# A change to a kernel

A Trainium2 kernel in raw Bass. Each change is traced through the code before it is run; then its result is given, and at the end why.

## The inputs

From the reference program:

~~~python
D_MODEL = 1024
BATCH = 1
SEQ = 128
DEPTH = 2
DEC_BATCH = 1
DEC_SEQ = 256
PAST_LEN = 128
GRID_W = 64
N_ATTN_LAYERS = (DEPTH + 1) // 2
N_FOURIER_LAYERS = DEPTH // 2
HEAD_DIM = 64
ATTN_WIDTH = D_MODEL // 2
N_HEADS = ATTN_WIDTH // HEAD_DIM
N_KV_HEADS = N_HEADS // 4
KV_GROUPS = N_HEADS // N_KV_HEADS
KV_WIDTH = N_KV_HEADS * HEAD_DIM
WINDOW = 128
Q_BLOCK = 128
POOL_WINDOWS = (2, 4, 8, 16)
POOL_GROUPS = len(POOL_WINDOWS)
POOL_WIDTH = D_MODEL // 2
POOL_GROUP_DIM = POOL_WIDTH // POOL_GROUPS
MIX_IN_A = ATTN_WIDTH + 2 * KV_WIDTH + POOL_WIDTH
MIX_OUT_A = ATTN_WIDTH + POOL_WIDTH
FOURIER_GROUPS = 4
FOURIER_WIDTH = D_MODEL
FOURIER_GROUP_DIM = FOURIER_WIDTH // FOURIER_GROUPS
N_EXPERT_GROUPS = 4
EXPERTS_PER_GROUP = 4
N_EXPERTS = N_EXPERT_GROUPS * EXPERTS_PER_GROUP
TOP_K = 2
D_EXPERT = D_MODEL // 2
ROPE_THETA = 10000.0
EPS = 1e-6
NEG = -1e30
kernel_name = "hybrid_dit_window_pool_fourier_hmoe_step"
~~~

The reference program's inputs, by name, type and shape:

~~~text
x_prompt: float32 [1, 128, 1024]
x_sample: float32 [1, 256, 1024]
cache_k: float32 [1, 1, 128, 2, 64]
cache_v: float32 [1, 1, 128, 2, 64]
c: float32 [1, 1024]
c_ctx: float32 [1024]
ada_w: float32 [2, 1024, 6144]
ada_b: float32 [2, 6144]
norm_mix: float32 [2, 1024]
norm_ffn: float32 [2, 1024]
a_w_in: float32 [1, 1024, 1280]
a_q_norm: float32 [1, 64]
a_k_norm: float32 [1, 64]
a_sink: float32 [1, 8]
pool_w: float32 [1, 4, 128, 128]
pool_scale: float32 [1, 512]
a_w_out: float32 [1, 1024, 1024]
f_w_in: float32 [1, 1024, 1024]
f_w_out: float32 [1, 1024, 1024]
router_g_w: float32 [2, 1024, 4]
router_g_b: float32 [2, 4]
router_e_w: float32 [2, 1024, 16]
router_e_b: float32 [2, 16]
moe_w1: float32 [2, 16, 1024, 512]
moe_w3: float32 [2, 16, 1024, 512]
moe_w2: float32 [2, 16, 512, 1024]
~~~

## The kernel

This version passes the check below. Parts that the changes do not touch are left out, as marked.

~~~python
from contextlib import ExitStack
import concourse.bass as bass
from concourse import mybir
import numpy as np
F32 = mybir.dt.float32
BF16 = mybir.dt.bfloat16
I32 = mybir.dt.int32
ALU = mybir.AluOpType
ACT = mybir.ActivationFunctionType
AX = mybir.AxisListType
P = 128
D = 1024
KT = D // P
L = 2
SEQ = 128
DEC = 256
TOK = SEQ + DEC
NT = TOK // P
# ... lines 19 to 25 left out
NPG = 4
# ... lines 27 to 34 left out
FG = 4
FD = D // FG
HALF = 512
BLK = 64
PAIRS = 2 * TOK
NPAIR = NE // 2
NOV = (PAIRS - NE) // BLK
NTHR = -(-TOK // BLK) - 1
EPS = 1e-6
GRID_W = 64
WINDOW = 128
LOWEST = -3.0e38
# ... lines 47 to 53 stand in the diff
MIX_GATE = [ADA.index((l, 4)) for l in range(L)]
LAST_GATE = [ADA.index((l, 10)) for l in range(L)]
def constant_columns():
    out = {}
    p = np.arange(P)
    out["ident"] = np.eye(P)
# ... lines 60 to 63 left out
    rows = {
        "iota": np.arange(2 * BLK),
        "eps": [EPS],
        "desc": np.arange(NG, 0, -1),
        "limit": BLK * np.arange(1, NTHR + 1),
        "tri": (np.arange(NE)[None, :] < np.arange(NE)[:, None]).astype(float).ravel(),
        "jrow": np.arange(NOV),
        "first": BLK * np.arange(NE),
        "shift": BLK * NE - BLK - BLK * np.arange(NE),
# ... lines 73 to 76 left out
def attention_columns():
# ... lines 78 to 93 left out
    def band(T, w):
        t = np.arange(T)
        lo, hi = np.clip(t - w // 2, 0, T), np.clip(t + w // 2, 0, T)
        s = np.arange(T)[:, None]
        m = ((s >= lo) & (s < hi)) / (hi - lo).astype(float) - np.eye(T)
# ... lines 99 to 101 left out
    out["band_lat"] = lat.reshape(NPG, 2, P, DEC).transpose(2, 0, 1, 3).reshape(P, -1)
    return out
FH = FD // 2
FEATURE_SLOTS = np.arange(FH)
FREQ_SLOTS = np.concatenate([np.arange(0, FH, 2), np.arange(1, FH, 2)])
def slot_order(slots):
    partners = np.where(slots == 0, FH, FD - slots)
    return np.concatenate([g * FD + np.concatenate([slots, partners]) for g in range(FG)])
def fourier_columns():
# ... lines 111 to 117 left out
    middle = np.cos(np.pi * FEATURE_SLOTS)[:, None] * FD ** -0.5
    of_differences = np.zeros((FH, FH // 2))
    of_differences[0, :] = FD ** -0.5
    out["sums"] = np.concatenate([middle, of_sums], 1)
# ... lines 122 to 139 left out
class Turns:
    def __init__(self, banks):
        self.banks, self.at, self.filled = banks, 0, 0
        self.emptied = {"act": 0, "dve": 0}
        self.last = {}
        self.of = {}
    def fill(self, key, who, bank=None):
        if bank is None:
            bank = self.banks[self.at % len(self.banks)]
            self.at += 1
        self.filled += 1
        before = None
        if bank in self.last:
            _, _, who0, k0, _ = self.of[self.last[bank]]
            assert k0 is not None
            before = (who0, k0)
        self.of[key] = [bank, self.filled, who, None, before]
        self.last[bank] = key
    def empty(self, key):
        who = self.of[key][2]
        self.emptied[who] += 1
        self.of[key][3] = self.emptied[who]
    def add(self, key, who, bank=None):
        self.fill(key, who, bank)
        self.empty(key)
    def all_free(self):
        self.at = 0
        self.last = {}
def plan():
    t = Turns(list(range(7)))
    marks = {}
    def ada_product(n):
        t.add(("ada", n), "act")
# ... lines 173 to 178 left out
    def ada(n0, n1):
        for n in range(n0, n1):
            ada_product(n)
            if n > n0:
                ada_read(n - 1)
        ada_read(n1 - 1)
# ... lines 185 to 189 left out
        for hh in range(2):
# ... lines 191 to 212 left out
    for n in range(3):
        ada_product(n)
        if n > 0:
            ada_read(n - 1)
    norm(0, 0, 1, step=t.fill)
    ada_product(3)
    ada_read(2)
    ada_read(3)
    for i in range(2):
        for q in range(2):
            t.empty(("norm", 0, i, q))
    norm(0, 2)
    for c in range(len(W_IN_COLS)):
        for i in range(NT):
            t.add(("z", c, i), "act" if i % 2 or c == 2 else "dve")
    for g in range(NPG):
        t.add(("pool", g), "act")
        if g > 0:
            t.add(("pooled", g - 1), "act")
    t.add(("pooled", NPG - 1), "act")
    ada(4, 7)
# ... lines 234 to 239 left out
    def values(i, half):
        for n in range(4 * half, 4 * half + 4):
            t.add(("PT", i, n), "act")
        if half:
            t.add(("oT", i), "dve", bank=7)
    scores(0, 0)
    scores(0, 1)
    ada(7, 9)
    scores(1, 0)
    ada_product(9)
# ... lines 250 to 252 left out
    ada_product(10)
# ... lines 254 to 256 left out
    ada(11, 13)
    values(1, 0)
    ada_product(13)
    scores(2, 1)
    ada_read(13)
    ada(14, 16)
    values(1, 1)
    ada_product(16)
    values(2, 0)
    ada_read(16)
    ada_product(17)
# ... lines 268 to 273 left out
    ada_product(20)
    norm(2, 0)
    ada_product(21)
    norm(2, 1, 2)
    ada_read(20)
# ... lines 279 to 290 stand in the diff
    return t.of, marks
def build(nc, x_prompt, x_sample, cache_k, cache_v, c, c_ctx, ada_w, ada_b, norm_mix, norm_ffn,
          a_w_in, a_q_norm, a_k_norm, a_sink, pool_w, pool_scale, a_w_out, f_w_in, f_w_out,
          router_g_w, router_g_b, router_e_w, router_e_b, moe_w1, moe_w3, moe_w2,
          const, att_const, four_const, y_prompt, y_sample, new_k, new_v):
    turn, marks = plan()
# ... lines 297 to 300 left out
    for n in W_IN_COLS:
# ... lines 302 to 320 left out
    R_MIX, R_FFN, R_CCTX, R_C, R_PS = 0, L * KT, 2 * L * KT, 2 * L * KT + KT, 2 * L * KT + 2 * KT
    N_ROWS = R_PS + NPG
    N_BROWS = L * 6 * KT
    ctx = ExitStack()
    with ctx:
        def sb(name, shape, dt=F32):
            return ctx.enter_context(nc.sbuf_tensor(name, shape, dt))
        def sem(name):
            return ctx.enter_context(nc.semaphore(name))
# ... lines 330 to 332 left out
        T = sb("T", [P, KT, TOK])
        Z = sb("Z", [P, 7424])
# ... lines 335 to 337 left out
        before_bf, ones_bf = (sb(f"{k}_bf", [P, P], BF16)[:, :] for k in ("before", "ones"))
# ... lines 339 to 345 left out
        cond = sb("cond", [P, KT, 32])
        mcol = sb("mcol", [P, L, 6, KT, 2])
        router_w = sb("router_w", [P, L, KT, 32])
# ... lines 349 to 352 left out
        pool_ws = sb("pool_ws", [P, NPG, P])
# ... lines 354 to 366 left out
        PC = sb("PC", [P, NH, P])
        pooled = PC[:, 0:6, :].rearrange("p a n -> p (a n)").rearrange("p (b n) -> p b n", b=2)
# ... lines 369 to 386 left out
        uT = hflat.rearrange("p (c n) -> p c n", c=KT)
        VW = 2 * FH + 1
# ... lines 389 to 396 left out
        xT = zone(2 * KT * B2).rearrange("p (b k s) -> p b k s", b=2, k=KT)
# ... lines 398 to 448 left out
        banks = [ctx.enter_context(nc.psum_tensor(f"bank{i}", [P, HALF], F32)) for i in range(8)]
        psU, psT = banks[0:2]
        psC = psU
        psX, psD, psK = banks[2:4], banks[4:6], banks[6:8]
        arrived = [sem(f"arrived{i}") for i in range(NS)]
        small_in = sem("small_in")
        params_in = sem("params_in")
        x_in = sem("x_in")
        special_in = sem("special_in")
        special_free = sem("special_free")
        full = sem("full")
        act_emptied = sem("act_emptied")
        dve_emptied = sem("dve_emptied")
        emptied = {"act": act_emptied, "dve": dve_emptied}
        cond_rows = sem("cond_rows")
        cols_ready = sem("cols_ready")
        zeroed = sem("zeroed")
        normed = sem("normed")
        affine_ready = sem("affine_ready")
        rms_ready = sem("rms_ready")
        qk_squares = sem("qk_squares")
        qk_sums = sem("qk_sums")
        qk_rms_ready = sem("qk_rms_ready")
        qk_ready = sem("qk_ready")
        kv_out_ready = sem("kv_out_ready")
        p_max = sem("p_max")
        p_exp = sem("p_exp")
        p_ready = sem("p_ready")
        pv_done = sem("pv_done")
        x_ready = sem("x_ready")
        g_shifted = sem("g_shifted")
# ... lines 480 to 485 stand in the diff
        kv_out_done = sem("kv_out_done")
        steps = ("sel_ready",
                 "weighted",
                 "gathered",
                 "x_cols",
# ... lines 491 to 501 left out
        pairs = [{k: sem(f"{k}_{l}") for k in steps} for l in range(L)]
        overs = [{k: sem(f"over_{k}_{l}") for k in steps + ("weights", "done")} for l in range(L)]
        block = ctx.enter_context(nc.Block())
        def last_use(n):
            for l in range(L):
                q = n - n_exp[l]
                if 0 <= q < 3 * NE:
                    p, m = q // 6, q % 6
                    if m < 4:
                        return pairs[l]["up_full"], 2 * p + m // 2 + 1
                    return pairs[l]["down_full"], p + 1
            for m in range(len(ADA)):
                if ada_at(m) == n:
                    return full, turn[("ada", m)][1]
            for first, keys in ((N_WIN, [("z", c, NT - 1) for c in range(len(W_IN_COLS))]),
                                (N_WOUT, [("out", 0, c, NT - 1) for c in range(2)]),
                                (N_FIN, [("uT", 4 * c + 3) for c in range(2)]),
                                (N_FOUT, [("out", 1, c, NT - 1) for c in range(2)])):
                if first <= n < first + len(keys):
                    return full, turn[keys[n - first]][1]
        def read_turn(n):
            return turn[("gate", n, 1) if ADA[n][1] in GATE_CHUNKS else ("adaT", n)]
        def stage_bank(key, e):
            bank, n, who, k, before = turn[key]
            taken[who] += 1
            assert k == taken[who], "an engine empties its banks in the plan's order"
            e.wait_ge(full, n)
            return banks[bank]
# ... lines 530 to 535 left out
        def _(sp):
            def weights(n, src):
                if n >= NS:
                    sp.wait_ge(*last_use(n - NS))
                w = src.shape[2]
                dst = ring[:, n % NS, 0:KT * w].rearrange("p (k n) -> p k n", k=KT)
                sp.dma_start(dst, src).then_inc(arrived[n % NS], 16)
            by_chunk = lambda a: a.rearrange("(k p) -> k p", p=P)
            for l in range(L):
                small_load(sp, rows[R_MIX + l * KT:R_MIX + (l + 1) * KT, :], by_chunk(norm_mix[l]), small_in)
                small_load(sp, rows[R_FFN + l * KT:R_FFN + (l + 1) * KT, :], by_chunk(norm_ffn[l]), small_in)
            small_load(sp, rows[R_CCTX:R_CCTX + KT, :], by_chunk(c_ctx), small_in)
            small_load(sp, rows[R_C:R_C + KT, :], by_chunk(c[0]), small_in)
            small_load(sp, rows[R_PS:R_PS + NPG, :], by_chunk(pool_scale[0]), small_in)
            small_load(sp, brows[:, :], ada_b.rearrange("l (k p) -> (l k) p", p=P), small_in)
# ... lines 551 to 556 stand in the diff
                    for n, src in enumerate(before1):
                        weights(N_MIX1 + n, src)
                def expert(e, k, w):
                    n = n0 + k
                    kk = KT if k < 4 else FC
                    dst = ring[:, n % NS, :].rearrange("p (k n) -> p k n", k=kk)
                    sp.dma_start(dst, w[l, bass.ds(e, 1), :, :].rearrange("a (k p) n -> p (a k) n", p=P))\
                      .then_inc(arrived[n % NS], 16)
                items = [(0, moe_w1), (0, moe_w3), (1, moe_w1), (1, moe_w3), (0, moe_w2), (1, moe_w2)]
                for k, (u, w) in enumerate(items):
                    sp.wait_ge(*last_use(n0 + k - NS))
                    expert(u, k, w)
                with sp.Fori(1, NPAIR - 1) as i:
                    for k, (u, w) in enumerate(items):
                        if k < 4:
                            sp.wait_ge(s["up_full"], i * 2 + (k // 2 - 1))
                        else:
                            sp.wait_ge(s["down_full"], i)
                        expert(i * 2 + u, k, w)
                for k, (u, w) in enumerate(items[:5]):
                    if k < 4:
                        sp.wait_ge(s["up_full"], 2 * (NPAIR - 1) + k // 2 - 1)
                    else:
                        sp.wait_ge(s["down_full"], NPAIR - 1)
# ... lines 581 to 583 left out
                sp.dma_start(dst[:, 0:FC // 2], src[:, 0:FC // 2]).then_inc(arrived[(n0 + 5) % NS], 16)
                sp.dma_start(dst[:, FC // 2:], src[:, FC // 2:]).then_inc(late_half, 16)
                sp.wait_ge(plan_ready, l + 1)
                blocks = sp.value_load(plan_i[0:1, NOV:NOV + 1], min_val=0, max_val=NOV)
                with sp.If(blocks > 0):
                    with sp.Fori(0, NOV) as j:
                        with sp.If(j < blocks):
                            sp.wait_ge(s["down_full"], NPAIR)
                            sp.wait_ge(o["done"], j + 1)
                            ex = sp.value_load(plan_i[0:1, bass.ds(j, 1)], min_val=0, max_val=NE - 1)
                            for m, w in enumerate((moe_w1, moe_w3, moe_w2)):
                                kk = KT if m < 2 else FC
                                dst = ring[:, m, :].rearrange("p (k n) -> p k n", k=kk)
                                sp.dma_start(dst, w[l, bass.ds(ex, 1), :, :].rearrange("a (k p) n -> p (a k) n", p=P))\
                                  .then_inc(o["weights"], 16)
                sp.wait_ge(o["done"], blocks + 1)
            for i in range(NT):
                sp.wait_ge(x_ready, 3 * NT + i + 1)
                dst = y_prompt[0] if i == 0 else y_sample[0, (i - 1) * P:i * P, :]
                sp.dma_start(dst, x[:, i, :]).then_inc(out_done, 16)
            sp.wait_ge(out_done, 16 * NT)
            sp.wait_ge(kv_out_done, 32)
        @block.gpsimd
        def _(gp):
            gp.memset(router_w[:, :, :, :], 0.0)
            gp.memset(cond[:, :, :], 0.0).then_inc(zeroed, 1)
            gp.wait_ge(kv_out_ready, 1)
            gp.dma_start(new_k[0, 0].rearrange("s h d -> s (h d)"), qk[:, 0, AW:QKW]).then_inc(kv_out_done, 16)
            gp.dma_start(new_v[0, 0].rearrange("s h d -> s (h d)"), z[:, 0, AW + KVW:AW + 2 * KVW]).then_inc(kv_out_done, 16)
            for l in range(L):
                last = turn[("tokens", l, NT - 1, 1)]
                gp.wait_ge(full, last[1])
# ... lines 616 to 623 stand in the diff
                small_load(act, router_w[:, l, :, NG:NG + NE], router_e_w[l].rearrange("(k p) n -> p k n", p=P), params_in)
                small_load(act, router_b[:, l, 0:NG], router_g_b[l:l + 1, :].to_broadcast([P, NG]), params_in)
                small_load(act, router_b[:, l, NG:], router_e_b[l:l + 1, :].to_broadcast([P, NE]), params_in)
            small_load(act, sink_in[:, :], a_sink[0:1, :].to_broadcast([P, NH]), params_in)
            small_load(act, qk_gain[:, 0, :], a_q_norm[0:1, :].to_broadcast([P, HD]), params_in)
            small_load(act, qk_gain[:, 1, :], a_k_norm[0:1, :].to_broadcast([P, HD]), params_in)
# ... lines 630 to 633 left out
            def emptied_inc(ins):
                ins.then_inc(act_emptied, 1)
            def rms(s, t):
# ... lines 637 to 639 left out
                act.drain()
                act.activation(stat[:, 1, t:t + 1], stat[:, 0, t:t + 1], ACT.Sqrt, scale=1.0 / D, bias=con("eps"))\
                   .then_inc(rms_ready, 1)
            def ada_product(n):
                b = stage_bank(("ada", n), act)
                if n >= 2:
                    act.wait_ge(full, read_turn(n - 2)[1])
                emptied_inc(act.activation(ada_row[:, n % 2, :], b[:, :], ACT.Copy))
            def ada_read(n):
                l, cc = ADA[n]
                if cc in GATE_CHUNKS:
                    s = 2 * l + (cc >= 10)
                    if s > 0:
                        act.wait_ge(x_ready, NT * s)
                    for k in range(2):
                        b = stage_bank(("gate", n, k), act)
                        emptied_inc(act.activation(gate_b[:, k, HALF * (cc % 2):HALF * (cc % 2 + 1)], b[:, :], ACT.Copy))
            def ada(n0, n1):
                for n in range(n0, n1):
                    ada_product(n)
                    if n > n0:
                        ada_read(n - 1)
                ada_read(n1 - 1)
            def affine(s, t):
                l, f = s // 2, s % 2
                act.wait_ge(affine_ready, s + 1)
                b = stage_bank(("norm", s, t, 0), act)
                c = min(t, 1)
                for k in range(4):
                    last = act.activation(T[:, k, t * P:(t + 1) * P], b[:, k * P:(k + 1) * P], ACT.Identity,
                                          scale=mcol[:, l, 3 * f + 1, k, c:c + 1], bias=mcol[:, l, 3 * f, k, c:c + 1])
                emptied_inc(last)
            def norm_ffn_act(l):
# ... lines 673 to 678 left out
                ada_product(LAST_GATE[l])
                affine(s, 2)
            def exps(i, half):
                act.wait_ge(p_max, 2 * i + half + 1)
                w = SEQ if i == 0 else TOK
# ... lines 684 to 688 left out
            def turned(i, half):
                w = SEQ if i == 0 else TOK
                for n in range(4 * half, 4 * half + 4):
                    b = stage_bank(("PT", i, n), act)
                    if NH * i + n >= 4:
                        act.wait_ge(pv_done, (NH * i + n) // 2 - 1)
# ... lines 695 to 704 stand in the diff
                if turn[("z", cc, i)][2] == "act":
                    b = stage_bank(("z", cc, i), act)
                    w, a = W_IN_COLS[cc], sum(W_IN_COLS[:cc])
                    emptied_inc(act.activation(z[:, i, a:a + w], b[:, 0:w], ACT.Copy))
            for cc in range(2):
                for i in range(NT):
                    z_copy(cc, i)
            act.wait_ge(dve_emptied, turn[("z", 1, 2)][3])
            act.wait_ge(act_emptied, turn[("z", 1, 1)][3])
# ... lines 714 to 718 left out
            for g in range(NPG + 1):
                if g < NPG:
                    b = stage_bank(("pool", g), act)
                    if g >= 2:
                        act.wait_ge(full, turn[("pooled", g - 2)][1])
                    emptied_inc(act.activation(pooled[:, g % 2, :], b[:, 0:TOK], ACT.Copy))
                if g > 0:
                    b = stage_bank(("pooled", g - 1), act)
                    emptied_inc(act.activation(T[:, 4 + g - 1, :], b[:, 0:TOK], ACT.Identity,
                                               scale=colv[:, R_PS + g - 1:R_PS + g]))
            ada(4, 7)
            for cc in range(NH // 2):
                b = stage_bank(("qT", cc), act)
                emptied_inc(act.activation(qT[:, cc, :], b[:, 0:TOK], ACT.Copy))
            b = stage_bank("kT", act)
            emptied_inc(act.activation(kT, b[:, 0:TOK + PAST], ACT.Copy))
            exps(0, 0)
            exps(0, 1)
            ada(7, 9)
            ada_product(9)
            turned(0, 0)
            exps(1, 0)
            ada_product(10)
            turned(0, 1)
            exps(1, 1)
            ada(11, 13)
            turned(1, 0)
            exps(2, 0)
            ada_product(13)
            ada(14, 16)
            turned(1, 1)
            exps(2, 1)
            ada_product(16)
            turned(2, 0)
            ada_product(17)
            turned(2, 1)
            def tokens(l, i):
                for hh in range(2):
                    b = stage_bank(("tokens", l, i, hh), act)
                    emptied_inc(act.activation(h[:, i, HALF * hh:HALF * (hh + 1)], b[:, :], ACT.Copy))
            def moe(l):
                def up_copy(s, e, u):
                    act.wait_ge(s["up_full"], e + 1)
                    act.activation(up_s[:, u, :], psU[:, :], ACT.Copy).then_inc(s["up_out"], 1)
                def silu(s, e):
                    act.wait_ge(s["mid_full"], e + 1)
                    mid = psT[:, :].rearrange("p (k s) -> p k s", k=FC)
                    act.activation(sil, mid[:, :, 0:BLK], ACT.Silu).then_inc(s["silu_out"], 1)
                def comb_copy(s, p, b, w):
                    act.wait_ge(s["comb_full"], p + 1)
                    act.activation(Cs[0:w, b, :], psC[0:w, 0:TOK], ACT.Copy).then_inc(s["comb_out"], 1)
                def down_copy(s, p, w):
                    act.wait_ge(s["down_full"], p + 1)
                    out = ys if s is pairs[l] else ys_over
                    for hh in range(2):
                        last = act.activation(out[0:w, HALF * hh:HALF * (hh + 1)], psD[hh][0:w, :], ACT.Copy)
                    last.then_inc(s["down_out"], 1)
                def pair(p, b):
                    for u in range(2):
                        up_copy(pairs[l], p * 2 + u, u)
# ... lines 779 to 784 stand in the diff
                act.wait_ge(plan_ready, l + 1)
                blocks = act.value_load(plan_i[0:1, NOV:NOV + 1], min_val=0, max_val=NOV)
                with act.If(blocks > 0):
                    with act.Fori(0, NOV) as j:
                        with act.If(j < blocks):
                            up_copy(overs[l], j, 0)
                            silu(overs[l], j)
                            comb_copy(overs[l], j, 0, BLK)
                            down_copy(overs[l], j, BLK)
            for l in range(L):
                if l == 1:
                    rms(2, 0)
                    ada_product(20)
# ... lines 798 to 800 left out
                    ada_product(21)
                    affine(2, 1)
                    affine(2, 2)
                    ada_read(20)
                    ada_read(21)
# ... lines 806 to 824 stand in the diff
                emptied_inc(act.activation(lrow, b[:, 0:TOK], ACT.Copy))
                tokens(l, 1)
                tokens(l, 2)
                n = LAST_GATE[l]
                ada_product(n + 1)
# ... lines 830 to 839 left out
        def _(dve):
            def settle():
                dve.drain()
            def emptied_inc(ins):
                ins.then_inc(dve_emptied, 1)
# ... lines 845 to 851 left out
            def affine(s, t):
                l, f = s // 2, s % 2
                b = stage_bank(("norm", s, t, 1), dve)
                c = min(t, 1)
                for k in range(4):
                    last = dve.tensor_scalar(T[:, 4 + k, t * P:(t + 1) * P], b[:, k * P:(k + 1) * P],
                                             mcol[:, l, 3 * f + 1, 4 + k, c:c + 1], mcol[:, l, 3 * f, 4 + k, c:c + 1],
                                             ALU.mult, ALU.add)
                emptied_inc(last)
            def ada_read(n):
                l, cc = ADA[n]
                if cc in GATE_CHUNKS:
                    return
                b = stage_bank(("adaT", n), dve)
                src = b[:, :].rearrange("p (s q r) -> p s r q", s=4, q=4)[:, :, 0:2, :]
                k0 = 4 * (cc % 2)
                emptied_inc(dve.tensor_reduce(mcol[:, l, cc // 2, k0:k0 + 4, :], src, AX.X, ALU.add))
                if cc in (3, 9):
                    f = cc // 6
                    settle()
                    bias = bcol[:, (6 * l + 3 * f) * KT:(6 * l + 3 * f + 2) * KT]
                    m = mcol[:, l, 3 * f:3 * f + 2].rearrange("p v k c -> p (v k) c")
                    dve.tensor_tensor(m, m, bias.unsqueeze(2).to_broadcast([P, 2 * KT, 2]), ALU.add)
                    settle()
                    r = (R_MIX, R_FFN)[f]
                    gain = colv[:, r + l * KT:r + (l + 1) * KT].unsqueeze(2).to_broadcast([P, KT, 2])
# ... lines 878 to 880 left out
            def ada(n0, n1):
                for n in range(n0, n1):
                    ada_read(n)
            def gated_add(l):
                dve.wait_ge(act_emptied, turn[("gate", MIX_GATE[l] + 1, 1)][3])
                for hh in range(2):
                    for i in range(NT):
                        b = stage_bank(("out", l, hh, i), dve)
                        cs = slice(HALF * hh, HALF * (hh + 1))
                        n = NT * hh + i
                        gated = scratch[:, HALF * (n % 2):HALF * (n % 2 + 1)]
                        emptied_inc(dve.tensor_tensor(gated, b[:, :], gate_b[:, min(i, 1), cs], ALU.mult))
# ... lines 893 to 929 left out
            def route(l):
# ... lines 931 to 980 left out
                one_hot(pairs[l], 2 * BLK)
# ... lines 982 to 998 left out
                dve.scalar_tensor_tensor(off, ovb, float(BLK), con("shift"), ALU.mult, ALU.add)
# ... lines 1000 to 1003 left out
                dve.tensor_scalar(off, off, -float(BLK * NE), 1.0 / (BLK * NE), ALU.add, ALU.mult)
# ... lines 1005 to 1018 left out
                weighted(pairs[l], 0, 2 * BLK)
            def moe(l):
                def gather_out(s, n, b, q, w):
                    dve.wait_ge(s["gathered"], n + 1)
                    dve.tensor_copy(xT[:, b, 4 * q:4 * q + 4, 0:w], psX[q][:, 0:4 * w].rearrange("p (k s) -> p k s", k=4))\
                       .then_inc(s["x_cols"], 1)
                def hidden(s, e, u):
                    dve.wait_ge(s["silu_out"], e + 1)
                    mid = psT[:, :].rearrange("p (k s) -> p k s", k=FC)
                    dve.tensor_tensor(aT[:, u], sil, mid[:, :, BLK:2 * BLK], ALU.mult).then_inc(s["act_cols"], 1)
# ... lines 1029 to 1039 left out
                def pair(s, p, b, first=False):
                    w = 2 * BLK
                    select(s, 1 - b, w, None if first else p)
                    gather_out(s, p * 2 + 2, 1 - b, 0, w)
                    hidden(s, p * 2, 0)
                    gather_out(s, p * 2 + 3, 1 - b, 1, w)
                    hidden(s, p * 2 + 1, 1)
# ... lines 1047 to 1055 stand in the diff
                    for b in range(2):
                        pair(s, i * 2 + b, b)
                pair(s, NPAIR - 2, 0)
                last = NPAIR - 1
                add_back(s, last - 1, 0, NT)
                hidden(s, last * 2, 0)
# ... lines 1062 to 1066 left out
                with dve.If(blocks > 0):
                    with dve.Fori(0, NOV) as j:
                        with dve.If(j < blocks):
                            select(o, 0, BLK)
                            for q in range(2):
                                gather_out(o, j * 2 + q, 0, q, BLK)
                            hidden(o, j, 0)
                            add_back(o, j)
                            dve.drain().then_inc(o["done"], 1)
                dve.drain().then_inc(sums_ready, 1)
                dve.wait_ge(act_emptied, turn[("gate", LAST_GATE[l] + 1, 1)][3])
# ... lines 1078 to 1083 left out
                for n in range(2 * NT):
# ... lines 1085 to 1090 left out
                    ins = dve.tensor_tensor(x[:, i, cs], x[:, i, cs], gated, ALU.add)
# ... lines 1092 to 1096 left out
            dve.tensor_copy(before_bf, con("before"))
            dve.tensor_copy(ones_bf, con("ones"))
            dve.memset(Ms[:, NT, :], 0.0)
            b = stage_bank("rows", dve)
# ... lines 1101 to 1103 left out
            for k, r in enumerate((R_CCTX, R_C)):
                last = dve.tensor_copy(cond[:, :, k], b[:, 2 * P + r:2 * P + r + KT])
            emptied_inc(last)
            for t in range(NT):
                norm(0, t)
            ada(0, 4)
            for t in range(NT):
                affine(0, t)
            for cc in range(len(W_IN_COLS)):
                for i in range(NT):
                    if turn[("z", cc, i)][2] == "dve":
                        b = stage_bank(("z", cc, i), dve)
                        w, a = W_IN_COLS[cc], sum(W_IN_COLS[:cc])
                        emptied_inc(dve.tensor_copy(z[:, i, a:a + w], b[:, 0:w]))
# ... lines 1118 to 1155 left out
            def scores(i, half):
                w = SEQ if i == 0 else TOK
                a, e = 4 * half, 4 * half + 4
                for n in range(a, e):
# ... lines 1160 to 1163 left out
                    else:
                        m = att("mask")[:, (i - 1) * TOK:i * TOK]
                        emptied_inc(dve.scalar_tensor_tensor(out, b[:, 0:w], HD ** -0.5, m, ALU.mult, ALU.add))
# ... lines 1167 to 1178 left out
            def normalize(i, half):
                w = SEQ if i == 0 else TOK
# ... lines 1181 to 1190 left out
            def attended(i):
                b = stage_bank(("oT", i), dve)
                emptied_inc(dve.tensor_copy(T[:, 0:4, i * P:(i + 1) * P], b[:, :].rearrange("p (c n) -> p c n", c=4)))
            scores(0, 0)
            scores(0, 1)
            ada(7, 9)
# ... lines 1197 to 1206 left out
            ada(11, 13)
# ... lines 1208 to 1210 left out
            ada(14, 16)
# ... lines 1212 to 1218 left out
            dve.drain().then_inc(special_free, 1)
# ... lines 1220 to 1225 left out
            def halves_apart(key, g, out, op0, op1):
                b = stage_bank((key, 2 * g), dve)
                dve.wait_ge(act_emptied, turn[(key, 2 * g + 1)][3])
                dve.tensor_tensor(out[:, 2 * g, :], b[:, 0:TOK], out[:, 2 * g + 1, :], op0)
                settle()
# ... lines 1231 to 1238 stand in the diff
            for g in range(FG):
                halves_apart("fT", g, T, ALU.subtract, ALU.add)
            gated_add(1)
            route(1)
            moe(1)
        @block.tensor
        def _(pe):
            def begin(key):
                bank, n, who, k, before = turn[key]
                if before is not None:
                    pe.wait_ge(emptied[before[0]], before[1])
                return banks[bank]
            def done_by(*keys):
                for key in keys:
                    pe.wait_ge(emptied[turn[key][2]], turn[key][3])
            def item(n, w=HALF):
                pe.wait_ge(arrived[n % NS], 16 * (n // NS + 1))
                return ring[:, n % NS, 0:KT * w].rearrange("p (k n) -> p k n", k=KT)
            def ada_product(n):
                l, cc = ADA[n]
                w = item(ada_at(n))
                b = begin(("ada", n))
                gate = cc in GATE_CHUNKS
                for k in range(KT):
                    q = k % 4
                    last = pe.matmul(b[32 * q:32 * q + 32, :], cond[:, k, :], w[:, k, :],
                                     start=(k < 4), stop=(k >= 4 and not gate), skip_group_check=True)
                if gate:
                    for q in range(4):
                        r = (l * ADA_C + cc) * 4 + q
                        last = pe.matmul(b[32 * q:32 * q + 32, q * P:(q + 1) * P],
                                         ident[0:N_BROWS, r:r + 1].to_broadcast([N_BROWS, 32]), brows[:, :],
                                         start=False, stop=True, skip_group_check=True)
                last.then_inc(full, 1)
            def ada_read(n):
                done_by(("ada", n))
                row = ada_row[:, n % 2, :]
                if ADA[n][1] in GATE_CHUNKS:
                    for k in range(2):
                        b = begin(("gate", n, k))
                        pe.matmul(b[:, :], con(f"spread{k}"), row, start=True, stop=True).then_inc(full, 1)
                else:
                    b = begin(("adaT", n))
                    for q in range(4):
                        last = pe.transpose(b[:, q * P:(q + 1) * P], row[:, q * P:(q + 1) * P], ident)
                    last.then_inc(full, 1)
            def ada(n0, n1):
                for n in range(n0, n1):
                    ada_product(n)
                    if n > n0:
                        ada_read(n - 1)
                ada_read(n1 - 1)
            def norm(s, *tiles):
                for t in tiles:
                    pe.wait_ge(normed, NT * s + t + 1)
                    for q in range(2):
                        b = begin(("norm", s, t, q))
# ... lines 1296 to 1298 left out
                        last.then_inc(full, 1)
            def normed_cols(s, t=NT - 1):
                done_by(("norm", s, t, 0), ("norm", s, t, 1))
            def project(l, n0):
                for hh in range(2):
# ... lines 1304 to 1310 stand in the diff
                            norm(2 * l + 1, 0)
                norm(2 * l + 1, 1)
                ada_product(LAST_GATE[l])
                norm(2 * l + 1, 2)
            def tokens(l, t):
                for hh in range(2):
                    b = begin(("tokens", l, t, hh))
                    for q in range(4):
                        last = pe.transpose(b[:, q * P:(q + 1) * P], T[:, 4 * hh + q, t * P:(t + 1) * P], ident)
                    last.then_inc(full, 1)
            def route(l):
                pe.wait_ge(params_in, loads[params_in])
                logits = begin(("logits", l))
                for t in range(NT):
                    if t == NT - 1:
                        tokens(l, 0)
                    normed_cols(2 * l + 1, t)
                    for k in range(KT):
                        q = k % 4
                        cs = slice(t * P, (t + 1) * P)
                        last = pe.matmul(logits[32 * q:32 * q + 32, cs], router_w[:, l, k, :], T[:, k, cs],
                                         start=(k < 4), stop=(k >= 4), skip_group_check=True)
                last.then_inc(full, 1)
                tokens(l, 1)
                done_by(("logits", l))
                b = begin(("router", l))
                for t in range(NT):
                    last = pe.transpose(b[:, t * P:(t + 1) * P], lrow[:, t * P:(t + 1) * P], ident)
                last.then_inc(full, 1)
                tokens(l, 2)
                n = LAST_GATE[l]
                ada_product(n + 1)
                ada_read(n)
                b = begin(("rank", l))
# ... lines 1345 to 1352 left out
                last.then_inc(full, 1)
                ada_read(n + 1)
            def moe(l):
                s, o = pairs[l], overs[l]
                n0 = n_exp[l]
                pe.wait_ge(act_emptied, marks[l]["act"])
                pe.wait_ge(dve_emptied, marks[l]["dve"])
                def gather(q, w, s):
                    for k in range(4):
                        for t in range(NT):
                            kk = 4 * q + k
                            last = pe.matmul(psX[q][:, k * w:(k + 1) * w], h[:, t, kk * P:(kk + 1) * P], Sel[:, t, 0:w],
                                             start=(t == 0), stop=(t == NT - 1))
                    last.then_inc(s["gathered"], 1)
                def up(s, b, s0, w1, w3):
                    for k in range(KT):
                        for q, w in enumerate((w1, w3)):
                            last = pe.matmul(psU[BLK * q:BLK * (q + 1), :], xT[:, b, k, s0:s0 + BLK], w[:, k, :],
                                             start=(k == 0), stop=(k == KT - 1), skip_group_check=True)
                    last.then_inc(s["up_full"], 1)
                def middle(s, u):
# ... lines 1374 to 1385 left out
                def back(s, n, b, w):
                    t, hh = n // 2, n % 2
# ... lines 1388 to 1392 left out
                def pair(i, p, b, first=False, last=False):
# ... lines 1394 to 1408 left out
                    for u in range(2):
                        if u == 0:
                            pe.wait_ge(s["x_cols"], p * 2 + 2)
# ... lines 1412 to 1419 left out
                        else:
                            if u == 0:
                                pe.wait_ge(s["sel_ready"], p + 2)
                                pe.wait_ge(s["x_cols"], p * 2 + 2)
# ... lines 1424 to 1454 left out
                with pe.If(blocks > 0):
# ... lines 1456 to 1458 left out
                    with pe.Fori(0, NOV) as j:
                        with pe.If(j < blocks):
# ... lines 1461 to 1463 left out
                            pe.wait_ge(o["x_cols"], j * 2 + 2)
# ... lines 1465 to 1493 left out
            pe.transpose(b[:, 2 * P:2 * P + N_ROWS], rows_silu[:, :], ident[0:N_ROWS, 0:N_ROWS]).then_inc(full, 1)
# ... lines 1495 to 1504 left out
            for cc in range(len(W_IN_COLS)):
                wd = W_IN_COLS[cc]
                w = item(N_WIN + cc, wd)
                for i in range(NT):
# ... lines 1509 to 1512 left out
                    last.then_inc(full, 1)
# ... lines 1514 to 1517 left out
            def pooled_map(g):
                done_by(("pool", g))
                b = begin(("pooled", g))
                pe.matmul(b[:, 0:TOK], pool_ws[:, g, :], pooled[:, g % 2, :], start=True, stop=True).then_inc(full, 1)
            for g in range(NPG):
# ... lines 1523 to 1528 left out
                last.then_inc(full, 1)
# ... lines 1530 to 1534 left out
            for cc in range(NH // 2):
                b = begin(("qT", cc))
                for i in range(NT):
                    last = pe.transpose(b[:, i * P:(i + 1) * P], qk[:, i, cc * P:(cc + 1) * P], ident)
                last.then_inc(full, 1)
            b = begin("kT")
            for i in range(NT):
                pe.transpose(b[:, i * P:(i + 1) * P], qk[:, i, AW:QKW], ident)
            pe.transpose(b[:, TOK:TOK + PAST], ckT_in[:, :], ident).then_inc(full, 1)
            done_by("kT")
            def scores(i, half):
                for n in range(4 * half, 4 * half + 4):
                    cc, kv = n // 2, n % 2
                    b = begin(("score", i, n))
                    rows_ = slice(HD * kv, HD * (kv + 1))
                    q = qT[rows_, cc, i * P:(i + 1) * P]
                    keys = kT[rows_, 0:SEQ] if i == 0 else kT[rows_, SEQ:TOK + PAST]
                    pe.matmul(b[:, 0:keys.shape[1]], q, keys, start=True, stop=True).then_inc(full, 1)
            def values(i, half):
                pe.wait_ge(p_ready, 2 * i + half + 1)
                keys = [0] if i == 0 else [1, 2, NT]
                ob = begin(("oT", i))
                def turn_head(n):
                    b = begin(("PT", i, n))
                    for k in range(len(keys)):
                        last = pe.transpose(b[:, k * P:(k + 1) * P], heads(i, n, n + 1)[:, 0, k * P:(k + 1) * P], ident)
                    last.then_inc(full, 1)
                def products(n):
                    done_by(("PT", i, n + 1))
# ... lines 1564 to 1576 left out
                if half:
                    pe.drain().then_inc(full, 1)
            scores(0, 0)
            scores(0, 1)
            ada(7, 9)
            scores(1, 0)
            ada_product(9)
# ... lines 1584 to 1586 left out
            ada_product(10)
# ... lines 1588 to 1590 left out
            ada(11, 13)
            values(1, 0)
            ada_product(13)
            scores(2, 1)
            ada_read(13)
            ada(14, 16)
            values(1, 1)
            ada_product(16)
            values(2, 0)
            ada_read(16)
# ... lines 1601 to 1607 stand in the diff
            ada_product(20)
            norm(2, 0)
            ada_product(21)
# ... lines 1611 to 1634 stand in the diff
                          start=True, stop=True, skip_group_check=True)
                for q in range(2):
# ... lines 1637 to 1650 stand in the diff
NAMES = ["x_prompt", "x_sample", "cache_k", "cache_v", "c", "c_ctx", "ada_w", "ada_b", "norm_mix",
         "norm_ffn", "a_w_in", "a_q_norm", "a_k_norm", "a_sink", "pool_w", "pool_scale", "a_w_out",
         "f_w_in", "f_w_out", "router_g_w", "router_g_b", "router_e_w", "router_e_b", "moe_w1",
         "moe_w3", "moe_w2"]
def kernel(**inputs):
# ... lines 1656 to 1677 left out
~~~

## The check

Each version is built for the chip and then run in the instruction-level simulator with its race detector on. The run must end, and the outputs must be finite and agree with the reference within bounds. A version can fail by a data race, a semaphore race, a deadlock, NaN or inf, wrong values, a read of memory that it has not written, or a refusal by the build. The simulator fills memory that was never written with NaN and refuses most reads of bytes that still belong to an earlier tile.

## Change 1, to the kernel above

~~~diff
--- before.py
+++ after.py
@@ -47,7 +47,7 @@
 NS = 6
 SLOT = KT * HALF
 ADA_C = 6 * D // HALF
-W_IN_COLS = [512, 512, 256]
+W_IN_COLS = [256, 512, 512]
 ADA = [(0, n) for n in range(10)] + [(1, n) for n in (0, 1, 2, 3, 6, 7, 8, 9)] + [(0, 10), (0, 11)] + \
       [(1, n) for n in (4, 5, 10, 11)]
 GATE_CHUNKS = (4, 5, 10, 11)
@@ -279,12 +279,13 @@
     ada_read(21)
     for f in range(KT):
         t.add(("uT", f), "act" if f % 2 else "dve")
-    for i in range(NT):
-        for g in range(FG):
-            t.add(("v", i, g), "dve" if (i * FG + g) % 2 else "act")
+    for g in range(FG):
+        for i in range(NT):
+            t.add(("v", i, g), "dve" if (g * NT + i) % 2 else "act")
+    t.fill("fM", "act", bank=7)
     for f in range(KT):
         t.add(("fT", f), "act" if f % 2 else "dve")
-    t.add("fM", "act", bank=7)
+    t.empty("fM")
     project(1)
     route(1)
     marks[1] = dict(t.emptied)
@@ -480,6 +481,7 @@
         g_exp = sem("g_exp")
         ms_ready = sem("ms_ready")
         plan_ready = sem("plan_ready")
+        middle_out_done = sem("middle_out_done")
         sums_ready = sem("sums_ready")
         late_half = sem("late_half")
         out_done = sem("out_done")
@@ -551,6 +553,10 @@
             small_load(sp, cst[:, :], const, small_in)
             for n, src in enumerate(before0):
                 weights(n, src)
+                if n == 0:
+                    sp.dma_start(x[:, 0, :], x_prompt[0]).then_inc(x_in, 16)
+                if n == 1:
+                    sp.dma_start(x[:, 1:NT, :], x_sample[0].rearrange("(t p) n -> p t n", p=P)).then_inc(x_in, 16)
             for l in range(L):
                 n0, s, o = n_exp[l], pairs[l], overs[l]
                 if l == 1:
@@ -616,8 +622,6 @@
                 gp.memset(acc[:, :, :], 0.0).then_inc(zeroed, 1)
         @block.scalar
         def _(act):
-            act.dma_start(x[:, 0, :], x_prompt[0]).then_inc(x_in, 16)
-            act.dma_start(x[:, 1:NT, :], x_sample[0].rearrange("(t p) n -> p t n", p=P)).then_inc(x_in, 16)
             act.wait_ge(zeroed, 1)
             for l in range(L):
                 small_load(act, router_w[:, l, :, 0:NG], router_g_w[l].rearrange("(k p) n -> p k n", p=P), params_in)
@@ -695,10 +699,12 @@
                     emptied_inc(act.activation(PT[:, n % 4, 0:w], b[:, 0:w], ACT.Copy))
             act.wait_ge(small_in, loads[small_in])
             act.activation(rows_silu[:, :], rows[:, :], ACT.Silu).then_inc(cond_rows, 1)
+            ada_product(0)
             act.wait_ge(x_in, 32)
             for t in range(NT):
                 rms(0, t)
-            ada(0, 4)
+            ada_product(1)
+            ada(2, 4)
             for t in range(NT):
                 affine(0, t)
             def z_copy(cc, i):
@@ -779,6 +785,10 @@
                         silu(pairs[l], p * 2 + u)
                     comb_copy(pairs[l], p, b, 2 * BLK)
                     down_copy(pairs[l], p, 2 * BLK)
+                for q in range(2):
+                    act.wait_ge(pairs[l]["gathered"], q + 1)
+                    act.activation(xT[:, 0, 4 * q:4 * q + 4, :], psX[q][:, :].rearrange("p (k s) -> p k s", k=4), ACT.Copy)\
+                       .then_inc(pairs[l]["x_cols"], 1)
                 with act.Fori(0, NPAIR // 2) as i:
                     for b in range(2):
                         pair(i * 2 + b, b)
@@ -806,19 +816,24 @@
                     for g in range(FG):
                         b = stage_bank(("uT", 2 * g + 1), act)
                         emptied_inc(act.activation(uT[:, 2 * g + 1, :], b[:, 0:TOK], ACT.Copy))
-                    for i in range(NT):
-                        for g in range(FG):
+                    for g in range(FG):
+                        for i in range(NT):
                             if turn[("v", i, g)][2] == "act":
                                 b = stage_bank(("v", i, g), act)
                                 emptied_inc(act.activation(v[:, i, g, :], b[:, 0:VW], ACT.Copy))
+                    middle = banks[turn["fM"][0]]
+                    def middle_out(g):
+                        act.wait_ge(dve_emptied, turn[("fT", 2 * g)][3])
+                        return act.activation(T[0:1, 2 * g + 1, :], middle[32 * g:32 * g + 1, 0:TOK], ACT.Copy)\
+                                  .then_inc(middle_out_done, 1)
                     for g in range(FG):
                         b = stage_bank(("fT", 2 * g + 1), act)
                         emptied_inc(act.activation(T[:, 2 * g + 1, :], b[:, 0:TOK], ACT.Copy))
-                    middle = stage_bank("fM", act)
-                    for g in range(FG):
-                        act.wait_ge(dve_emptied, turn[("fT", 2 * g)][3])
-                        last = act.activation(T[0:1, 2 * g + 1, :], middle[32 * g:32 * g + 1, 0:TOK], ACT.Copy)
-                    emptied_inc(last)
+                        if g > 0:
+                            middle_out(g - 1)
+                    stage_bank("fM", act)
+                    middle_out(FG - 1)
+                    emptied_inc(act.drain())
                 norm_ffn_act(l)
                 tokens(l, 0)
                 b = stage_bank(("logits", l), act)
@@ -1047,9 +1062,8 @@
                     if not first:
                         add_back(s, p - 1)
                 s, o = pairs[l], overs[l]
-                for q in range(2):
-                    gather_out(s, q, 0, q, 2 * BLK)
                 dve.wait_ge(zeroed, l + 2)
+                dve.wait_ge(s["gathered"], 2)
                 pair(s, 0, 0, first=True)
                 pair(s, 1, 1)
                 with dve.Fori(1, NPAIR // 2 - 1) as i:
@@ -1231,8 +1245,8 @@
                 emptied_inc(dve.tensor_tensor(out[:, 2 * g + 1, :], b[:, 0:TOK], out[:, 2 * g + 1, :], op1))
             for g in range(FG):
                 halves_apart("uT", g, uT, ALU.add, ALU.subtract)
-            for i in range(NT):
-                for g in range(FG):
+            for g in range(FG):
+                for i in range(NT):
                     if turn[("v", i, g)][2] == "dve":
                         b = stage_bank(("v", i, g), dve)
                         emptied_inc(dve.tensor_copy(v[:, i, g, :], b[:, 0:VW]))
@@ -1304,7 +1318,14 @@
                     w = item(n0 + hh)
                     for i in range(NT):
                         b = begin(("out", l, hh, i))
+                        if l == 0 and hh == 0:
+                            done_by(("oT", i), ("pooled", NPG - 1))
+                        if l == 1 and (hh, i) == (0, 0):
+                            done_by(("fT", KT - 4))
+                            pe.wait_ge(middle_out_done, FG - 1)
                         for k in range(KT):
+                            if l == 1 and (hh, i, k) == (0, 0, KT - 2):
+                                done_by(("fT", KT - 2), "fM")
                             last = pe.matmul(b[:, :], T[:, k, i * P:(i + 1) * P], w[:, k, :], start=(k == 0), stop=(k == KT - 1))
                         last.then_inc(full, 1)
                         if (hh, i) == (1, 1):
@@ -1601,7 +1622,6 @@
             ada_product(17)
             values(2, 1)
             ada_read(17)
-            done_by(("oT", 2), ("pooled", NPG - 1))
             project(0, N_WOUT)
             route(0)
             moe(0)
@@ -1611,24 +1631,31 @@
             norm(2, 1, 2)
             ada_read(20)
             ada_read(21)
-            normed_cols(2)
             for cc in range(2):
                 w = item(N_FIN + cc)
                 for q in range(4):
                     b = begin(("uT", 4 * cc + q))
+                    if cc == 0 and q == 0:
+                        for t in range(NT):
+                            normed_cols(2, t)
+                            for k in range(KT):
+                                last = pe.matmul(b[:, t * P:(t + 1) * P], w[:, k, 0:P], T[:, k, t * P:(t + 1) * P],
+                                                 start=(k == 0), stop=(k == KT - 1))
+                        last.then_inc(full, 1)
+                        continue
                     for k in range(KT):
                         last = pe.matmul(b[:, 0:TOK], w[:, k, q * P:(q + 1) * P], T[:, k, :], start=(k == 0), stop=(k == KT - 1))
                     last.then_inc(full, 1)
             pe.wait_ge(special_in, 32)
-            done_by(("uT", KT - 2))
-            for i in range(NT):
-                for g in range(FG):
+            for g in range(FG):
+                done_by(("uT", 2 * g))
+                for i in range(NT):
                     b = begin(("v", i, g))
                     sums, differences = (uT[:, 2 * g + n, i * P:(i + 1) * P] for n in range(2))
                     pe.matmul(b[:, 0:FH + 1], sums, four("sums"), start=True, stop=False, skip_group_check=True)
                     pe.matmul(b[:, 1 + FH // 2:1 + FH], differences, four("odd"), start=False, stop=True, skip_group_check=True)
                     pe.matmul(b[:, 1 + FH:VW], differences, four("sines"), start=True, stop=True).then_inc(full, 1)
-            done_by(("v", NT - 1, FG - 1), ("v", NT - 1, FG - 2))
+            done_by(("v", NT - 1, FG - 1), ("v", NT - 2, FG - 1))
             tl = four("time_lat").rearrange("p (s c t) -> p s c t", s=2, c=2)
             def along_tokens(out, g, a, e, part):
                 pe.matmul(out[:, 0:SEQ], v[:, 0, g, a:e], four("time_ctx")[:, part * SEQ:(part + 1) * SEQ],
@@ -1637,14 +1664,13 @@
                     last = pe.matmul(out[:, SEQ:TOK], v[:, 1 + q, g, a:e], tl[:, q, part, :],
                                      start=(q == 0), stop=(q == 1), skip_group_check=True)
                 return last
-            for g in range(FG):
-                along_tokens(begin(("fT", 2 * g)), g, 1, 1 + FH, 0).then_inc(full, 1)
-                along_tokens(begin(("fT", 2 * g + 1)), g, 1 + FH, VW, 1).then_inc(full, 1)
             b = begin("fM")
             for g in range(FG):
                 last = along_tokens(b[32 * g:32 * g + 1, :], g, 0, 1, 0)
             last.then_inc(full, 1)
-            done_by(("fT", KT - 2), "fM")
+            for g in range(FG):
+                along_tokens(begin(("fT", 2 * g)), g, 1, 1 + FH, 0).then_inc(full, 1)
+                along_tokens(begin(("fT", 2 * g + 1)), g, 1 + FH, VW, 1).then_inc(full, 1)
             project(1, N_FOUT)
             route(1)
             moe(1)
~~~

### Trace

1. Hunks in order.
- `W_IN_COLS` becomes `[256, 512, 512]`: z chunks, weight items `N_WIN + cc`, offsets `a`.
- `plan`: `("v", i, g)` goes g-major; `fM` is filled on bank 7 before the fT turns and emptied after them.
- New semaphore `middle_out_done`.
- The two x loads move from the scalar queue to sync, same `x_in`.
- ACT start: `ada_product(0)` before the x wait, `ada_product(1)` and `ada(2, 4)` after rms.
- ACT `moe`: ACT evacuates psX[0] and psX[1] into `xT[:, 0]` and increments `x_cols`.
- ACT Fourier: v order, `middle_out(g)` interleaved, `fM` emptied by a drain.
- DVE `moe`: two `gather_out` calls go, replaced by a wait on `gathered` >= 2. DVE v order.
- PE `project`: waits on oT per tile, on fT 4, then fT 6 and `fM` mid-group.
- PE: the oT/pooled wait goes from the tail; the first uT bank is split by token tile; v g-major; `fM` before fT.

2. W_IN_COLS. The z offsets are now 0:256, 256:768 and 768:1280. q and k plus v end at 512 + 2*128 = 768, so chunks 0 and 1 cover exactly q, k and v, and chunk 2 is the pool part. ACT waits after chunk 1 on `turn[("z", 1, 2)]` and `turn[("z", 1, 1)]`; both engines' last copies of chunks 0 and 1 are covered. Chunk 2 is all ACT, in the plan and in `turn`. The DMA takes its width from `src.shape[2]` and the item from `wd`. The lines building the sources, the PE wait for pool and the DVE norm of q/k are left out; the printed waits suit the new split.

3. x loads. `weights(0)` and `weights(1)` have no wait, as n < NS = 6, so sync reaches both loads. Each adds 16, and the only printed wait is `act.wait_ge(x_in, 32)`, the full count. Nothing printed writes x earlier.

4. ACT start. Can `ada_product(0)` deadlock before rms? It needs PE's first product, which needs `cond`, which DVE makes from rows after `cond_rows`; DVE does that before `norm(0, t)`, the part that needs rms. No cycle. ADA[0..3] are not gate chunks, so ACT's `ada_read` of them does nothing, and ACT's empties remain ada 0, 1, 2, 3 as planned. `ada_product(2)` waits for adaT 0, which PE issues after ada 1. Where rms puts its squares is left out (lines 637-639), so an alias with `ada_row` cannot be excluded by sight.

5. First uT bank. Three groups of eight matmuls write b[:, 0:128], 128:256, 256:384. Each group ends before the next starts. Does the second start damage the first? The Trainium skill's PSUM page says the start clears only bits over the bank, not data, and group 0 receives no further add. `normed_cols(2, t)` waits for both engines' affine of tile t, and T is read only at tile t. After the loop all three tiles are covered, so later q need no wait. One `full` increment is issued, as planned.

6. v order. Index g*NT+i: (g=0,i=0) is ACT, (0,1) DVE, (1,0) is 3 so DVE, (3,2) is 11 so DVE, (3,1) is 10 so ACT. Plan, PE, ACT and DVE all go g outer, i inner, so `stage_bank`'s assertion holds. `done_by(("uT", 2 * g))`: is the odd half ready too? `halves_apart` increments `dve_emptied` on the second write, to `out[:, 2 * g + 1]`, so both are. The final `done_by` takes index 11 on DVE and 10 on ACT, the last of each engine. A v copy may now run while DVE makes uT 2..7, but uT is in hflat; v's place is left out. T's readers are all earlier on PE.

7. fM. PE signals fM, then fT 0..7; plan fills match. ACT reads bank 7 in `middle_out(0)` with no `stage_bank("fM")`. Is this ordered? ACT has already waited for `full` at fT 3, above fM's number, and PE finishes matmuls in order. Each call also waits `dve_emptied` of fT 2g, after DVE's write of T[:, 2g+1], so row 0 is overwritten last. fT turns use banks 0 to 6, so there is no conflict with bank 7.

8. `emptied_inc(act.drain())`: ACT's empties go fT 1, 3, 5, 7, then fM, which the plan repeats. The drain completes after `middle_out(3)`, so fM's count covers it.

9. `project(1)`, hh=0, i=0. fT 4 on DVE covers chunks 0 to 5. `middle_out_done` >= 3 needs three increments, all ACT's in FIFO order, hence g = 0, 1, 2: chunks 1, 3, 5. Before k=6, fT 6 and fM cover chunks 6 and 7. ACT reaches `middle_out(2)` after copying fT 7, already issued by PE. No cycle. The open accumulation group is alone in its bank.

10. `project(0)`. Tile i reads T at columns of i; chunks 0:4 come from oT(i), waited, chunks 4:8 from pooled 3, waited. At hh=1 all three waits have passed.

11. MoE evacuation. ACT reads psX[q] with 512 columns, 4 by 128, into xT's 4 by 128: legal, shapes equal. `gathered` >= 1 for q=0, >= 2 for q=1; PE writing bank 3 while ACT reads bank 2 is apart. Do ACT and DVE increments of `x_cols` mix? DVE's first increment is the third: it waits for `gathered` >= 3. PE's printed waits `p * 2 + 2` give 2 at p=0 before it can refill psX[0], so both ACT increments precede any DVE one. The value 2 is met only by ACT's. The exact place of that gather is left out, but psX[0] cannot be refilled safely without such a wait.

12. The removed `gather_out` calls carried DVE's wait for `gathered`; `select` then overwrites Sel. `dve.wait_ge(s["gathered"], 2)` restores it. DVE's later write to xT[:, 0] in pair 1 waits for `gathered` >= 5, which follows PE's `x_cols` >= 2 wait.

13. xT lies in a `zone`; DVE's drains and its wait on `gathered` used to protect it against DVE's own earlier use. Now ACT's write follows `gathered`, which follows Sel's readiness, which is late in DVE's route. Route work after `one_hot` (plan, weighted) could run beside it; whether any of it shares xT's zone is left out. ACT's preceding work is before `moe`, so PE's first gathers need nothing later from ACT.

14. Weighing. Every printed wait, count and bank closes. The riskiest new access is ACT's write of `xT[:, 0]` with its shared `x_cols`, closed by `act.wait_ge(pairs[l]["gathered"], q + 1)` and PE's `x_cols` waits. The residual doubt is unseen aliasing, which would be a race. The forecast is a pass.

Verdict before the run: it passes the check (chance of passing: 78 in 100).

### Result

The version passed the check.

## Why change 1 passed

A near version failed with a data race:

~~~text
RaceCondition: Single-core race (core 0)
READ(Z) without proper synchronization with prior op WRITE(Z) which is Activation instruction #256, but this READ is only synchronized with Activation instructions through #255.
Prior Instruction I-842 : ACT Activation wait:S[full]>=176 out=[dt.float32@Z_set+1799:[[7424, 128], [1, 257]]] in=[dt.float32@bank2_set:[[512, 128], [1, 257]], 0, 1, 0] func=ActivationFunctionType.Copy  update:S[act_emptied]++1
[cut]
~~~

From that version to this one:

~~~diff
--- before.py
+++ after.py
@@ -1656,5 +1656,5 @@
                     pe.matmul(b[:, 1 + FH // 2:1 + FH], differences, four("odd"), start=False, stop=True, skip_group_check=True)
                     pe.matmul(b[:, 1 + FH:VW], differences, four("sines"), start=True, stop=True).then_inc(full, 1)
-            done_by(("v", NT - 1, FG - 1), ("v", NT - 1, FG - 2))
+            done_by(("v", NT - 1, FG - 1), ("v", NT - 2, FG - 1))
             tl = four("time_lat").rearrange("p (s c t) -> p s c t", s=2, c=2)
             def along_tokens(out, g, a, e, part):
~~~

The easiest place to break was the PE wait before the token stage, `done_by(("v", NT - 1, FG - 1), ("v", NT - 2, FG - 1))`. The change makes the v turns group-major, with `"dve" if (g * NT + i) % 2 else "act"`. Indices run 0 to 11. DVE's last is 11 (i=2, g=3) and ACT's last is 10 (i=1, g=3), so these two keys cover all twelve copies.

The near version kept `("v", NT - 1, FG - 2)`: i=2, g=2, index 8, an ACT copy but only its fifth of six. PE then waited one `act_emptied` count short. The message says exactly that: the read of Z is synchronized "only" through #255, while the writer is Activation #256, a 257-column Copy out of bank 2, and `VW = 2 * FH + 1` is 257. The reader is likely the `fM` matmul for g=3, which takes `v[:, 1 + q, g, a:e]` with q=0; the message does not name it.

In the kernel before the change the order was tile-major, so `("v", NT - 1, FG - 2)` was index 10, ACT's last, and the same line sufficed. The rule comes from the code, where a wait on one count covers only the copies up to it, and the message confirms it.

The trace in hindsight. Step 6 decided it: it computed indices 11 on DVE and 10 on ACT and called them "the last of each engine", which recounts right and is the very point where the near version broke. Step 14 ranked the `xT` write as riskiest; its line holds too. Steps 2, 4, 6, 11 and 13 leaned on left-out lines: the z consumers, the squares of `rms`, v's place, the place of the gather in PE's `pair`, and `xT`'s zone. The result settles these open doubts for the simulator's race detector only; on the chip they are not run.

To carry over. When a loop over copies shared by two engines changes its nesting, recompute which key is each engine's last in the new order, and check that the consumer's wait names those keys.
